# Reworking the SBUF budget of the second half: scratch tiles moved into existing weight and output tags, a third wide weight slot, smaller DMA scratch

A Trainium2 kernel in Tile, reviewed for correctness before it was run.

## The reference

~~~python
import math
import jax, jax.numpy as jnp
from jax import lax
import numpy as np
D_MODEL = 1024
BATCH = 1
SEQ = 2048
DEPTH = 1
N_MIXERS = 4
D_FF = 4 * D_MODEL
RMS_EPS = 1e-6
CONV_KERNEL = 31
SHORT_CONV = 3
FOX_HEADS = 16
FOX_HEAD_DIM = D_MODEL // FOX_HEADS
Q_BLOCK = 128
GLA_HEADS = 4
GLA_DK = D_MODEL // 2
GLA_DV = D_MODEL
GLA_DK_HEAD = GLA_DK // GLA_HEADS
GLA_DV_HEAD = GLA_DV // GLA_HEADS
GLA_GATE_RANK = 16
GLA_TAU = 16.0
GLA_CHUNK = 64
kernel_name = "interleaved_conv_fox_gla_hybrid"
def _layers_of(m):
    return len(range(m, DEPTH, N_MIXERS))
def rms_norm(x, g):
    x32 = x.astype(jnp.float32)
    y = x32 * lax.rsqrt(jnp.mean(x32 * x32, axis=-1, keepdims=True) + RMS_EPS)
    return (y * g.astype(jnp.float32)).astype(x.dtype)
def layer_norm(x, g, b):
    x32 = x.astype(jnp.float32)
    mu = jnp.mean(x32, axis=-1, keepdims=True)
    xc = x32 - mu
    y = xc * lax.rsqrt(jnp.mean(xc * xc, axis=-1, keepdims=True) + RMS_EPS)
    return (y * g.astype(jnp.float32) + b.astype(jnp.float32)).astype(x.dtype)
def conformer_conv(x, w_in, b_in, conv_w, conv_b, ln_g, ln_b, w_out, b_out):
    a, g = jnp.split(x @ w_in + b_in, 2, axis=-1)
    h = a * jax.nn.sigmoid(g)
    h = lax.conv_general_dilated(
        h, conv_w[:, None, :].astype(h.dtype), window_strides=(1,),
        padding=[(CONV_KERNEL - 1, 0)],
        dimension_numbers=("NWC", "WIO", "NWC"),
        feature_group_count=D_MODEL) + conv_b
    h = jax.nn.silu(layer_norm(h, ln_g, ln_b))
    return h @ w_out + b_out
def short_gated_conv(x, w_in, conv_w, w_out):
    S = x.shape[1]
    gate_b, gate_c, h = jnp.split(x @ w_in, 3, axis=-1)
    u = gate_c * h
    up = jnp.pad(u, ((0, 0), (SHORT_CONV - 1, 0), (0, 0)))
    conv = conv_w[0] * up[:, 0:S]
    for k in range(1, SHORT_CONV):
        conv = conv + conv_w[k] * up[:, k:k + S]
    return (gate_b * conv) @ w_out
def forgetting_attention(x, w_qkv, q_g, k_g, w_f, b_f, w_out):
    Bsz, S, _ = x.shape
    q, k, v = jnp.split(x @ w_qkv, 3, axis=-1)
    heads = lambda t: t.reshape(Bsz, S, FOX_HEADS, FOX_HEAD_DIM).transpose(0, 2, 1, 3)
    q = rms_norm(heads(q), q_g)
    k = rms_norm(heads(k), k_g)
    v = heads(v)
    log_f = jax.nn.log_sigmoid((x @ w_f + b_f).astype(jnp.float32))
    c = jnp.cumsum(log_f, axis=1).transpose(0, 2, 1)
    n_blk = S // Q_BLOCK
    qb = q.reshape(Bsz, FOX_HEADS, n_blk, Q_BLOCK, FOX_HEAD_DIM).transpose(2, 0, 1, 3, 4)
    cb = c.reshape(Bsz, FOX_HEADS, n_blk, Q_BLOCK).transpose(2, 0, 1, 3)
    starts = jnp.arange(n_blk, dtype=jnp.int32) * Q_BLOCK
    key_pos = jnp.arange(S, dtype=jnp.int32)
    scale = FOX_HEAD_DIM ** -0.5
    def block(args):
        q_i, c_i, start = args
        s = jnp.einsum("bhqd,bhkd->bhqk", q_i, k).astype(jnp.float32) * scale
        s = s + c_i[..., :, None] - c[:, :, None, :]
        q_pos = start + jnp.arange(Q_BLOCK, dtype=jnp.int32)
        s = jnp.where(key_pos[None, :] <= q_pos[:, None], s, -jnp.inf)
        p = jax.nn.softmax(s, axis=-1)
        return jnp.einsum("bhqk,bhkd->bhqd", p.astype(v.dtype), v)
    o = lax.map(block, (qb, cb, starts))
    o = o.transpose(1, 0, 3, 2, 4).reshape(Bsz, S, D_MODEL)
    return o @ w_out
def gated_linear_attention(x, w_in, w_g1, w_g2, b_g, o_g, w_out):
    Bsz, S, _ = x.shape
    q, k, v, r = jnp.split(x @ w_in, [GLA_DK, 2 * GLA_DK, 2 * GLA_DK + GLA_DV], axis=-1)
    log_a = jax.nn.log_sigmoid(((x @ w_g1) @ w_g2 + b_g).astype(jnp.float32)) / GLA_TAU
    nc = S // GLA_CHUNK
    def chunks(t, dh):
        return t.astype(jnp.float32).reshape(Bsz, nc, GLA_CHUNK, GLA_HEADS, dh).transpose(1, 0, 3, 2, 4)
    qc = chunks(q, GLA_DK_HEAD) * (GLA_DK_HEAD ** -0.5)
    kc = chunks(k, GLA_DK_HEAD)
    vc = chunks(v, GLA_DV_HEAD)
    b = jnp.cumsum(chunks(log_a, GLA_DK_HEAD), axis=-2)
    b_last = b[..., -1:, :]
    q_t = qc * jnp.exp(b)
    k_t = kc * jnp.exp(-b)
    k_dec = kc * jnp.exp(b_last - b)
    causal = jnp.tril(jnp.ones((GLA_CHUNK, GLA_CHUNK), dtype=bool))
    att = jnp.where(causal, jnp.einsum("nbhtd,nbhsd->nbhts", q_t, k_t), 0.0)
    o_intra = jnp.einsum("nbhts,nbhse->nbhte", att, vc)
    def step(state, inp):
        q_i, kd_i, v_i, dl_i = inp
        o_i = jnp.einsum("bhtd,bhde->bhte", q_i, state)
        state = state * jnp.exp(dl_i)[..., None] + jnp.einsum("bhsd,bhse->bhde", kd_i, v_i)
        return state, o_i
    s0 = jnp.zeros((Bsz, GLA_HEADS, GLA_DK_HEAD, GLA_DV_HEAD), jnp.float32)
    _, o_inter = lax.scan(step, s0, (q_t, k_dec, vc, b_last[..., 0, :]))
    o = rms_norm(o_intra + o_inter, o_g)
    o = o.transpose(1, 0, 3, 2, 4).reshape(Bsz, S, GLA_DV).astype(x.dtype)
    return (o * jax.nn.silu(r)) @ w_out
def squared_relu_mlp(x, w1, w2):
    return jnp.square(jax.nn.relu(x @ w1)) @ w2
def setup_inputs(seed: int = 0) -> dict:
    key = jax.random.key(seed)
    ks = iter(jax.random.split(key, 40))
    f32 = jnp.float32
    def nrm(shape, scale):
        return jax.random.normal(next(ks), shape, f32) * scale
    def gain(shape):
        return 1.0 + nrm(shape, 0.05)
    nA, nB, nC, nD = (_layers_of(m) for m in range(N_MIXERS))
    D = D_MODEL
    return {
        "x": nrm((BATCH, SEQ, D), 1.0),
        "mix_norm": gain((DEPTH, D)),
        "mlp_norm": gain((DEPTH, D)),
        "mlp_w1": nrm((DEPTH, D, D_FF), D ** -0.5),
        "mlp_w2": nrm((DEPTH, D_FF, D), D_FF ** -0.5),
        "a_w_in": nrm((nA, D, 2 * D), D ** -0.5),
        "a_b_in": nrm((nA, 2 * D), 0.02),
        "a_conv_w": nrm((nA, CONV_KERNEL, D), CONV_KERNEL ** -0.5),
        "a_conv_b": nrm((nA, D), 0.02),
        "a_ln_g": gain((nA, D)),
        "a_ln_b": nrm((nA, D), 0.02),
        "a_w_out": nrm((nA, D, D), D ** -0.5),
        "a_b_out": nrm((nA, D), 0.02),
        "b_w_in": nrm((nB, D, 3 * D), D ** -0.5),
        "b_conv_w": nrm((nB, SHORT_CONV, D), SHORT_CONV ** -0.5),
        "b_w_out": nrm((nB, D, D), D ** -0.5),
        "c_w_qkv": nrm((nC, D, 3 * D), D ** -0.5),
        "c_q_norm": gain((nC, FOX_HEAD_DIM)),
        "c_k_norm": gain((nC, FOX_HEAD_DIM)),
        "c_w_f": nrm((nC, D, FOX_HEADS), 0.1 * D ** -0.5),
        "c_b_f": 2.0 + nrm((nC, FOX_HEADS), 1.0),
        "c_w_out": nrm((nC, D, D), D ** -0.5),
        "d_w_in": nrm((nD, D, 2 * GLA_DK + 2 * GLA_DV), D ** -0.5),
        "d_w_g1": nrm((nD, D, GLA_GATE_RANK), D ** -0.5),
        "d_w_g2": nrm((nD, GLA_GATE_RANK, GLA_DK), GLA_GATE_RANK ** -0.5),
        "d_b_g": nrm((nD, GLA_DK), 0.02),
        "d_o_norm": gain((nD, GLA_DV_HEAD)),
        "d_w_out": nrm((nD, GLA_DV, D), GLA_DV ** -0.5),
    }
def reference(x, mix_norm, mlp_norm, mlp_w1, mlp_w2,
              a_w_in, a_b_in, a_conv_w, a_conv_b, a_ln_g, a_ln_b, a_w_out, a_b_out,
              b_w_in, b_conv_w, b_w_out,
              c_w_qkv, c_q_norm, c_k_norm, c_w_f, c_b_f, c_w_out,
              d_w_in, d_w_g1, d_w_g2, d_b_g, d_o_norm, d_w_out):
    for i in range(DEPTH):
        m, j = i % N_MIXERS, i // N_MIXERS
        h = rms_norm(x, mix_norm[i])
        if m == 0:
            y = conformer_conv(h, a_w_in[j], a_b_in[j], a_conv_w[j], a_conv_b[j],
                               a_ln_g[j], a_ln_b[j], a_w_out[j], a_b_out[j])
        elif m == 1:
            y = short_gated_conv(h, b_w_in[j], b_conv_w[j], b_w_out[j])
        elif m == 2:
            y = forgetting_attention(h, c_w_qkv[j], c_q_norm[j], c_k_norm[j],
                                     c_w_f[j], c_b_f[j], c_w_out[j])
        else:
            y = gated_linear_attention(h, d_w_in[j], d_w_g1[j], d_w_g2[j], d_b_g[j],
                                       d_o_norm[j], d_w_out[j])
        x = x + y
        x = x + squared_relu_mlp(rms_norm(x, mlp_norm[i]), mlp_w1[i], mlp_w2[i])
    return x
_drawn_inputs = setup_inputs
def setup_inputs(seed=0):
    import zlib
    import numpy as np
    out = dict(_drawn_inputs(seed))
    spreads = {}
    factors = {'a_b_in': 4.834, 'a_conv_b': 2.802, 'a_ln_b': 5.095, 'a_b_out': 3.09}
    for name, (base, spread) in spreads.items():
        noise = np.random.default_rng([zlib.crc32(name.encode()), seed]).standard_normal(out[name].shape)
        drawn = base * np.exp(spread * noise) if base else spread * noise
        out[name] = __import__('jax').numpy.asarray(drawn.astype(out[name].dtype))
    for name, factor in factors.items():
        out[name] = (out[name] * factor).astype(out[name].dtype)
    return out
~~~

## The kernel before

This version passed the check below.

~~~python
from contextlib import ExitStack
import numpy as np
import concourse.bass as bass
import concourse.tile as tile
from concourse import mybir
from concourse._compat import with_exitstack
from concourse.masks import make_identity
F32 = mybir.dt.float32
F32R = mybir.dt.float32r
AF = mybir.ActivationFunctionType
ALU = mybir.AluOpType
PSUM = bass.MemoryType.PSUM
P = 128
D = 1024
S = 2048
F = 4096
TAPS = 31
HALO = TAPS - 1
EPS = 1e-6
T = 512
NB = S // T
KD = D // P
NF = F // P
G = 4
NG = NF // G
WAIT, GAP, LATE = 7, 9, 2
EARLY = 12
N_LD = {"in": 4, "out": 2}
START = ((8, 6), (18, 6))
HT = HALO + T
V_MIX, V_BIN, V_CB, V_LG, V_LB, V_BO, V_MLP = 0, 8, 24, 32, 40, 48, 56
NV = 64
@with_exitstack
def conformer_mlp(ctx: ExitStack, tc, xT, w_in, w_out, w1, w2, vecs, conv_w, outT):
    nc = tc.nc
    pool = lambda name, **k: ctx.enter_context(tc.tile_pool(name=name, **k))
    const = pool("const", bufs=1)
    dram = pool("dram", bufs=1, space=bass.MemoryType.DRAM)
    psl = pool("psl", bufs=1, space=PSUM)
    front = ctx.enter_context(ExitStack())
    acts = sb = front.enter_context(tc.tile_pool(name="sb", bufs=1))
    n_act, n_tmp = 2 * KD, 4
    psp = front.enter_context(tc.tile_pool(name="psp", bufs=5, space=PSUM))
    psc = front.enter_context(tc.tile_pool(name="psc", bufs=2, space=PSUM))
    vec = const.tile([P, NV], F32, name="vec")
    nc.sync.dma_start(vec, vecs)
    cw = const.tile([P, KD, TAPS], F32, name="cw")
    nc.sync.dma_start(cw, conv_w)
    ident = const.tile([P, P], F32, name="ident")
    make_identity(nc, ident)
    nc.vector.tensor_scalar_mul(ident, ident, float(D))
    inv = const.tile([P, P], F32, name="inv")
    nc.vector.memset(inv, 1.0 / D)
    inv_r = const.tile([P, P], F32R, name="inv_r")
    nc.scalar.copy(inv_r, inv)
    mhalf = const.tile([P, NB], F32, name="mhalf")
    nc.gpsimd.memset(mhalf, -0.5)
    def v(col):
        return vec[:, col : col + 1]
    def halves(hl, src, eng):
        nc.scalar.copy(hl[:, 0, :], src)
        eng.tensor_sub(hl[:, 1, :], src, hl[:, 0, :].bitcast(F32))
    def act_tile():
        return acts.tile([P, 2, T], F32R, name="act", tag="act", bufs=n_act)
    def hid_tile():
        return sb.tile([P, 2, T], F32R, name="hid", tag="hid", bufs=2 * G)
    def act_split(src, eng=nc.vector):
        hl = act_tile()
        halves(hl, src, eng)
        return hl
    def hid_split(src, eng=nc.vector):
        hl = hid_tile()
        halves(hl, src, eng)
        return hl
    def raw_w():
        return sb.tile([P, KD * P], F32, name="raw", tag="raw", bufs=2)
    def w_tile():
        return sb.tile([P, 2, KD * P], F32R, name="w", tag="w", bufs=3)
    def load_w2(g, m, eng=nc.vector):
        raw, hl = raw_w(), w_tile()
        nc.sync.dma_start(raw.rearrange("p (s c) -> p s c", s=4), w2[g // 2, m // 4][:, :, g % 2, m // 2 % 2, :])
        halves(hl, raw, eng)
        def w(x, k, a):
            at = (2 * x + k % 2) * 2 * P + k // 2 * P
            return hl[:, a, at : at + P]
        return w
    def load_w(src, eng=nc.vector):
        raw, hl = raw_w(), w_tile()
        nc.sync.dma_start(raw, src)
        halves(hl, raw, eng)
        return lambda k, a: hl[:, a, k * P : (k + 1) * P]
    tasks = []
    def poll():
        for t in list(tasks):
            t[1] -= 1
            while t[1] <= 0:
                n = next(t[0], None)
                if n is None:
                    tasks.remove(t)
                    break
                t[1] = n
    def spawn(gen):
        tasks.append([gen, 1])
        return tasks[-1]
    def finish(t):
        for _ in t[0]:
            pass
        if t in tasks:
            tasks.remove(t)
    def mm(ps, w, xs):
        for k, x in enumerate(xs):
            for i, (a, b) in enumerate(((0, 0), (0, 1), (1, 0))):
                nc.tensor.matmul(
                    ps,
                    lhsT=w(k, a),
                    rhs=x[:, b, :],
                    start=k == 0 and i == 0,
                    stop=k == len(xs) - 1 and i == 2,
                )
            poll()
    def bank():
        return psp.tile([P, T], F32, name="ps", tag="ps")
    def halo_tile():
        return sb.tile([P, HT], F32, name="h", tag="h", bufs=2 * KD)
    def tmp(name, ln=False):
        return sb.tile([P, T], F32, name=name, tag="lt" if ln else "t", bufs=3 if ln else n_tmp)
    def stream(name, src, n=T, tag="st"):
        t = sb.tile([P, HT], F32, name=name, tag=tag, bufs=3)
        nc.sync.dma_start(t[:, :n], src)
        return t[:, :n]
    def x_tile(k, b):
        return stream("xt", xT[k * P : (k + 1) * P, b * T : (b + 1) * T])
    def stat_buf(ln, name, dtype):
        tag, bufs = ("lstat", 3) if ln else ("stat", 4)
        return sb.tile([P, T], dtype, name=name, tag=tag, bufs=bufs)
    class Stats:
        def __init__(self, ln, eng=nc.gpsimd):
            self.ln, self.eng, self.acc = ln, eng, None
        def bank(self):
            return psl.tile([P, T], F32, name="lps", tag="lps")
        def buf(self, name, dtype=F32):
            return stat_buf(self.ln, name, dtype)
        def add(self, k, t, eng=None):
            eng = eng or self.eng
            if k == 0:
                self.acc = t
            elif k == 1:
                out = self.buf("acc")
                eng.tensor_add(out, self.acc, t)
                self.acc = out
            else:
                eng.tensor_add(self.acc, self.acc, t)
        def add_square(self, k, t, eng=None):
            q = tmp("sq", self.ln)
            nc.scalar.activation(q, t, AF.Square)
            self.add(k, q, eng)
        def mean(self):
            with tc.high_priority():
                pm = self.bank()
                nc.tensor.matmul(pm, lhsT=inv, rhs=self.acc, start=True, stop=True)
                out = self.buf("mean")
                nc.scalar.copy(out, pm)
            return out
        def token_rstd(self):
            pv = self.bank()
            for t in range(T // P):
                nc.tensor.matmul(
                    pv[:, t : t + 1],
                    lhsT=self.acc[:, t * P : (t + 1) * P],
                    rhs=inv[:, 0:1],
                    start=True,
                    stop=True,
                )
            with tc.high_priority():
                var = sb.tile([P, T // P], F32, name="var", tag="var", bufs=2)
                nc.vector.tensor_scalar_add(var, pv[:, : T // P], EPS)
                r = sb.tile([P, T // P], F32, name="r", tag="r", bufs=2)
                nc.gpsimd.tensor_tensor(r, var, mhalf, op=ALU.pow)
                rr = sb.tile([P, 2, T // P], F32R, name="rr", tag="rr", bufs=2)
                nc.vector.tensor_copy(rr[:, 0, :], r)
                nc.vector.tensor_sub(rr[:, 1, :], r, rr[:, 0, :].bitcast(F32))
                dg = []
                for i in range(2):
                    dg.append(self.buf("dg", F32R))
                    for t in range(T // P):
                        half = rr[:, i, t : t + 1].bitcast(F32)
                        nc.vector.tensor_scalar_mul(dg[i][:, t * P : (t + 1) * P], ident, half)
            return dg
        def spread(self, dg):
            pr = self.bank()
            for i in range(2):
                nc.tensor.matmul(pr, lhsT=inv_r, rhs=dg[i], start=i == 0, stop=i == 1)
            with tc.high_priority():
                out = self.buf("rstd")
                nc.scalar.copy(out, pr)
            return out
        def rstd(self):
            with tc.high_priority():
                return self.spread(self.token_rstd())
        def rstd_later(self, wait, gap):
            yield wait
            dg = self.token_rstd()
            yield gap
            return self.spread(dg)
    def x_kept(k, b):
        t = halo_tile()[:, :T]
        nc.sync.dma_start(t, xT[k * P : (k + 1) * P, b * T : (b + 1) * T])
        return t
    def scaled(k, x):
        hl = act_tile()
        nc.scalar.mul(hl[:, 0, :], x, v(V_MIX + k))
        nc.vector.scalar_tensor_tensor(
            hl[:, 1, :], x, v(V_MIX + k), hl[:, 0, :].bitcast(F32), ALU.mult, ALU.subtract
        )
        return hl
    def normed(k, x, rs, sp):
        xn = tmp("xn")
        nc.vector.scalar_tensor_tensor(xn, x, v(V_MIX + k), rs, ALU.mult, ALU.mult)
        return sp(xn)
    tails = [const.tile([P, HALO], F32, name=f"tail{j}") for j in range(KD)]
    spill = [[dram.tile([P, HALO + T], F32, name=f"spill{j}_{i}") for i in range(2)] for j in range(KD)]
    conv_out = [[dram.tile([P, T], F32, name=f"conv{j}_{i}") for i in range(2)] for j in range(KD)]
    def glu_weights(j, eng=nc.gpsimd):
        return [load_w(w_in[c], eng) for c in (j, KD + j)]
    def glu_weights_early(j, eng):
        out = []
        for c in (j, KD + j):
            raw = raw_w()
            nc.sync.dma_start(raw, w_in[c])
            hl = [hid_split(raw[:, h * T : (h + 1) * T], eng) for h in range(2)]
            out.append(lambda k, a, hl=hl: hl[k // 4][:, a, k % 4 * P : (k % 4 + 1) * P])
        return out
    def glu_mm(w, xs):
        pa, pg = bank(), bank()
        mm(pa, w[0], xs)
        mm(pg, w[1], xs)
        return pa, pg
    def glu(j, b, pa, pg, rs=None):
        sg = tmp("sg")
        if rs is None:
            nc.scalar.activation(sg, pg, AF.Sigmoid, bias=v(V_BIN + KD + j))
        else:
            nc.vector.tensor_mul(sg, pg, rs)
            nc.scalar.activation(sg, sg, AF.Sigmoid, bias=v(V_BIN + KD + j))
            ar = tmp("ar")
            nc.vector.tensor_mul(ar, pa, rs)
            pa = ar
        keep = b < 2
        h = halo_tile() if keep else sb.tile([P, HT], F32, name="hs", tag="st", bufs=3)
        nc.vector.scalar_tensor_tensor(h[:, HALO : HALO + T], pa, v(V_BIN + j), sg, ALU.add, ALU.mult)
        if b == 0:
            nc.gpsimd.memset(h[:, :HALO], 0.0)
        else:
            nc.scalar.copy(h[:, :HALO], tails[j])
        if b < NB - 1:
            nc.scalar.copy(tails[j], h[:, T : T + HALO])
        if not keep:
            nc.sync.dma_start(spill[j][b - 2], h[:, : HALO + T])
        return h
    def conv(j, h):
        acc = psc.tile([P, T], F32, name="cacc", tag="cacc")
        nc.vector.tensor_scalar(acc, h[:, 0:T], cw[:, j, 0:1], v(V_CB + j), ALU.mult, ALU.add)
        for k in range(1, TAPS):
            out = acc if k < TAPS - 1 else h[:, HALO : HALO + T]
            nc.vector.scalar_tensor_tensor(out, h[:, k : k + T], cw[:, j, k : k + 1], acc, ALU.mult, ALU.add)
        return h[:, HALO : HALO + T]
    def normalised(j, xc, rs):
        y = tmp("y", True)
        nc.vector.tensor_mul(y, xc, rs)
        s = tmp("s", True)
        nc.scalar.activation(s, y, AF.Silu, scale=v(V_LG + j), bias=v(V_LB + j))
        return s
    def conv_kept(hs):
        st = Stats(True)
        for j in range(KD):
            st.add(j, conv(j, hs[j]))
        return st
    def ln_kept(hs, st):
        mu = st.mean()
        for j in range(KD):
            xc = hs[j][:, HALO : HALO + T]
            nc.vector.tensor_sub(xc, xc, mu)
            st.add_square(j, xc, nc.vector)
        rs = st.rstd()
        return [act_split(normalised(j, hs[j][:, HALO : HALO + T], rs)) for j in range(KD)]
    def ln_spilled(i):
        st = Stats(True)
        for j in range(KD):
            c = conv(j, stream("hc", spill[j][i], HT, "hc"))
            st.add(j, c)
            nc.sync.dma_start(conv_out[j][i], c)
        mu = st.mean()
        for j in range(KD):
            c = stream("c", conv_out[j][i], tag="hc")
            nc.vector.tensor_sub(c, c, mu)
            st.add_square(j, c, nc.vector)
            nc.sync.dma_start(conv_out[j][i], c)
        rs = st.rstd()
        for j in range(KD):
            s = normalised(j, stream("xc", conv_out[j][i], tag="hc"), rs)
            nc.sync.dma_start(conv_out[j][i], s)
    def project(b, ss, eng=nc.vector):
        x2, xs = [], []
        st = Stats(False)
        for m in range(KD):
            w = load_w(w_out[m], eng)
            ps = bank()
            mm(ps, w, ss)
            o = halo_tile()[:, :T]
            nc.vector.scalar_tensor_tensor(o, ps, v(V_BO + m), x_tile(m, b), ALU.add, ALU.add)
            x2.append(o)
            st.add_square(m, o)
        def norm():
            rs = yield from st.rstd_later(WAIT, GAP)
            for m in range(KD):
                xn = tmp("xn2")
                nc.vector.scalar_tensor_tensor(xn, x2[m], v(V_MLP + m), rs, ALU.mult, ALU.mult)
                xs.append(act_split(xn))
                yield 1
        return x2, xs, spawn(norm())
    def mlp_up(g, xs, eng=nc.vector):
        hid = [[] for _ in xs]
        for j in range(G):
            w = load_w(w1[g * G + j], eng)
            for i, x in enumerate(xs):
                ps = bank()
                mm(ps, w, x)
                r = tmp("relu")
                nc.scalar.activation(r, ps, AF.Relu)
                s = tmp("s2")
                nc.scalar.activation(s, r, AF.Square)
                hid[i].append(hid_split(s))
        return hid
    def mlp_down(g, blocks, hid, x2, eng=nc.vector):
        for m in range(KD):
            if m % 2 == 0:
                w = load_w2(g, m, eng)
            for i, b in enumerate(blocks):
                ps = bank()
                mm(ps, lambda k, a: w(m % 2, k, a), hid[i])
                nc.vector.tensor_add(x2[i][m], x2[i][m], ps)
                if g == NG - 1:
                    nc.gpsimd.dma_start(outT[m * P : (m + 1) * P, b * T : (b + 1) * T], x2[i][m])
    def mlp(g, blocks, x2, xs, eng=nc.vector):
        mlp_down(g, blocks, mlp_up(g, xs, eng), x2, eng)
    xs, hs = {b: [] for b in range(NB)}, {0: [], 1: []}
    raws, first = [raw_w(), raw_w()], [w_tile(), w_tile()]
    x0 = []
    for k in range(KD):
        x0.append(x_kept(k, 0))
        if k % 4 == 0:
            for i in range(2):
                part = slice(k * P, (k + 4) * P)
                nc.sync.dma_start(raws[i][:, part], w_in[i * KD][:, part])
                halves(first[i][:, :, part], raws[i][:, part], nc.vector)
        xs[0].append(scaled(k, x0[k]))
    ws = [[lambda k, a, hl=hl: hl[:, a, k * P : (k + 1) * P] for hl in first]]
    def start(b, x, out):
        st = Stats(False, nc.vector)
        for k in range(KD):
            st.add_square(k, x[k])
        rs = yield from st.rstd_later(*START[b])
        out.append(rs)
        if b:
            for k in range(KD):
                xs[b].append(normed(k, x[k], rs, act_split))
                yield 1
    rs0 = []
    t0 = spawn(start(0, x0, rs0))
    poll()
    ws.append(glu_weights_early(1, nc.vector))
    x1 = [x_kept(k, 1) for k in range(KD)]
    pss = [glu_mm(ws[0], xs[0])]
    t1 = spawn(start(1, x1, []))
    ws.append(glu_weights_early(2, nc.gpsimd))
    pss.append(glu_mm(ws[1], xs[0]))
    finish(t0)
    hs[0] += [glu(j, 0, *pss[j], rs0[0]) for j in range(2)]
    hs[0].append(glu(2, 0, *glu_mm(ws[2], xs[0]), rs0[0]))
    finish(t1)
    hs[1] += [glu(j, 1, *glu_mm(ws[j], xs[1])) for j in range(3)]
    def late(b, sp):
        st = Stats(False)
        for k in range(KD):
            st.add_square(k, x_tile(k, b))
            yield LATE
        rs = yield from st.rstd_later(WAIT, GAP)
        for k in range(KD):
            xs[b].append(normed(k, x_tile(k, b), rs, lambda t: sp(t, nc.gpsimd)))
            yield LATE
    t2 = spawn(late(2, hid_split))
    for j in range(3, KD):
        w = glu_weights(j)
        hs[0].append(glu(j, 0, *glu_mm(w, xs[0]), rs0[0]))
        if j == 6:
            finish(t2)
            t3 = spawn(late(3, act_split))
        hs[1].append(glu(j, 1, *glu_mm(w, xs[1])))
    finish(t3)
    def glu_late(j):
        w = glu_weights(j)
        for b in (2, 3):
            glu(j, b, *glu_mm(w, xs[b]))
    for j in range(KD - 1):
        glu_late(j)
    ss = ln_kept(hs[0], conv_kept(hs[0]))
    a2, a, t = project(0, ss, nc.gpsimd)
    glu_late(KD - 1)
    finish(t)
    for g in range(4):
        mlp(g, [0], [a2], [a], nc.gpsimd)
    hid = mlp_up(4, [a], nc.gpsimd)
    ss = ln_kept(hs[1], conv_kept(hs[1]))
    b2, b, t = project(1, ss, nc.gpsimd)
    mlp_down(4, [0], hid, [a2], nc.gpsimd)
    finish(t)
    for g in range(5):
        mlp(g, [1], [b2], [b], nc.gpsimd if g == 0 else nc.vector)
    for g in range(5, NG):
        mlp(g, [0, 1], [a2, b2], [a, b])
    for i in range(2):
        ln_spilled(i)
    front.close()
    def reopened(name, stack, **k):
        return stack.enter_context(tc.tile_pool(name=name, bufs=1, reuse_waits="tile", **k))
    psp = reopened("psb", ctx, space=PSUM)
    low, wts, high, mid, top, sb = [reopened(n, ctx) for n in ("low", "wts", "high", "mid", "top", "sb2")]
    taken = [0]
    def act_pair(name="act"):
        n = taken[0] % 14
        taken[0] += 1
        side, pool_, bufs = ("high", high, 6) if n < 6 else ("low", low, 8)
        return pool_.tile([P, 2, 2, T], F32R, name=name, tag=side, bufs=bufs)
    class Split:
        def __init__(self):
            self.pairs = []
        def add(self, src):
            k = len(self.parts())
            if k % 2 == 0:
                self.pairs.append([act_pair(), 0])
            self.pairs[-1][1] += 1
            halves(self.parts()[k], src, nc.vector)
        def add_pair(self, src):
            t = act_pair()
            self.pairs.append([t, 2])
            nc.scalar.copy(t[:, 0], src)
            nc.vector.tensor_sub(t[:, 1], src, t[:, 0].bitcast(F32))
        def parts(self):
            return [t[:, :, i, :] for t, n in self.pairs for i in range(n)]
    def mid_tile(name):
        return mid.tile([P, T], F32, name=name, tag="m", bufs=3)
    def tmp(name, ln=False):
        return mid_tile(name)
    def pair(name):
        return sb.tile([P, 2, T], F32, name=name, tag="pair", bufs=4)
    def stat_buf(ln, name, dtype):
        return sb.tile([P, 2, T], dtype, name=name, tag="pair", bufs=4)[:, 0, :]
    def pair_tile(name):
        return pair(name)[:, 0, :]
    def xbank():
        return psp.tile([P, T], F32, name="px", tag="ps", bufs=3)
    def ybank():
        return psp.tile([P, T], F32, name="py", tag="py", bufs=2)
    def zbank():
        return psp.tile([P, T], F32, name="pz", tag="pz", bufs=2)
    def w_split(src, eng=nc.vector):
        n = src.shape[-1]
        tag, bufs = ("wq", 2) if n == 2 * T else ("wh", 4)
        hl = wts.tile([P, 2, n], F32R, name="w", tag=tag, bufs=bufs)
        nc.scalar.copy(hl[:, 0, :n], src)
        eng.tensor_sub(hl[:, 1, :n], src, hl[:, 0, :n].bitcast(F32))
        return hl
    def raw_wq(src):
        t = top.tile([P, 2 * T], F32, name="rawq", tag="rawq", bufs=4)
        nc.sync.dma_start(t if src.shape == t.shape else t.rearrange("p (k q c) -> p k q c", k=2, q=2), src)
        return t
    def sum_tile(name):
        return mid.tile([P, 2 * T], F32, name=name, tag="s", bufs=2)
    def wide(name, tag="out"):
        return wts.tile([P, 2, T], F32, name=name, tag=tag, bufs=N_LD[tag])
    def loaded(src, name="ld"):
        t = wide(name, "in")
        if len(src.shape) == 2:
            t = t[:, 0, :]
        nc.sync.dma_start(t, src)
        return t
    def product(ps, hl, xs, offs, first=True):
        n = len(xs)
        for k, (off, x) in enumerate(zip(offs, xs)):
            for i, (a, b) in enumerate(((0, 0), (0, 1), (1, 0))):
                nc.tensor.matmul(
                    ps,
                    lhsT=hl[:, a, off : off + P],
                    rhs=x[:, b, :],
                    start=first and k == 0 and i == 0,
                    stop=k == n - 1 and i == 2,
                    skip_group_check=True,
                )
            poll()
    x2_pairs = [[dram.tile([P, 2, T], F32, name=f"x2_{b}_{m}") for m in range(KD // 2)] for b in range(2)]
    def x2d(b, m):
        return x2_pairs[b][m // 4 * 2 + m % 2][:, m // 2 % 2, :]
    def load_plain(src):
        raw = raw_wq(src)
        hl = w_split(raw)
        return lambda k, a: hl[:, a, k * P : (k + 1) * P]
    def project_spilled(b, ss, norm, w0=None):
        st = Stats(False)
        for m in range(KD):
            w = w0 if w0 and m == 0 else load_plain(w_out[m])
            ps = xbank()
            mm(ps, w, ss)
            xt = loaded(xT[m * P : (m + 1) * P, (b + 2) * T : (b + 3) * T], "xt")
            o = wide("x2")[:, 0, :]
            nc.vector.scalar_tensor_tensor(o, ps, v(V_BO + m), xt, ALU.add, ALU.add)
            nc.sync.dma_start(x2d(b, m), o)
            st.add_square(m, o)
        return spawn(norm(st))
    def x_normed(b, m, rs, xn):
        x = loaded(x2d(b, m), "x2")
        nc.vector.scalar_tensor_tensor(xn, x, v(V_MLP + m), rs, ALU.mult, ALU.mult)
        return xn
    HK = KD // 2
    form = {n: Split() for n in ("B11", "B21", "B22", "T1", "T2", "T3", "T4")}
    n0 = [None] * HK
    def norm_first(st):
        rs = yield from st.rstd_later(WAIT, GAP)
        for k in range(HK):
            if k == 0:
                first = act_pair("n0").bitcast(F32)
                n0[:2] = first[:, 0], first[:, 1]
            elif k > 1:
                n0[k] = sum_tile("n0").rearrange("p (y c) -> p y c", y=2)
            for y in range(2):
                form["B11" if y == 0 else "B21"].add(x_normed(0, y * HK + k, rs, n0[k][:, y, :]))
                yield 1
    def norm_second(st):
        rs = yield from st.rstd_later(WAIT, GAP)
        for k in range(HK):
            b11, b21 = n0[k][:, 0, :], n0[k][:, 1, :]
            b12 = x_normed(1, k, rs, mid_tile("n1"))
            t1, t2 = mid_tile("t1"), mid_tile("t2")
            nc.vector.tensor_sub(t1, b12, b11)
            b22 = x_normed(1, HK + k, rs, b11)
            nc.vector.tensor_sub(t2, b22, t1)
            form["T2"].add(t2)
            form["T1"].add(t1)
            yield 4
            nc.vector.tensor_sub(b12, b22, b12)
            form["T3"].add(b12)
            nc.vector.tensor_sub(b21, b21, t2)
            yield 4
        for k in range(HK):
            form["B22"].add(n0[k][:, 0, :])
            form["T4"].add(n0[k][:, 1, :])
            yield 4
    def second_input(i):
        ss = Split()
        for j in range(KD):
            ss.add(loaded(conv_out[j][i], "s"))
        return ss.parts()
    with tc.high_priority():
        w0 = load_plain(w_out[0])
        ss = second_input(0)
    ta = project_spilled(0, ss, norm_first, w0)
    tb = project_spilled(1, second_input(1), norm_second)
    finish(ta)
    NQ = NF // 2
    HIDDEN = ("B11", "B21", "B22", "B12")
    sums_d = dram.tile([P, 4, 2, T], F32, name="sums")
    hid_d = [dram.tile([P, 4, 4, T], F32, name=f"hid_{g}") for g in range(NQ // 4)]
    IN_ORDER = [k * P for k in range(HK)]
    def added(ps, t, out):
        nc.vector.tensor_add(out, ps, t)
        return out
    def squared_relu(c, src=None):
        nc.scalar.activation(c, c if src is None else src, AF.Relu)
        nc.scalar.activation(c, c, AF.Square)
        return c
    class Quad:
        def __init__(self, q):
            self.q, self.early = q, False
        def keep(self, n, t):
            i = HIDDEN.index(n)
            nc.gpsimd.dma_start(hid_d[self.q // 4][:, self.q % 4, i : i + t.shape[1], :], t)
        def product(self, ps, half, n, first=True):
            w, off = half
            product(ps, w, form[n].parts(), [off + k for k in IN_ORDER], first)
        def high(self):
            self.a1 = raw_wq(w1[2 * self.q])
            self.x = xbank()
        def split_high(self):
            w = w_split(self.a1)
            self.w11, self.w12 = (w, 0), (w, T)
        def sums(self):
            a2 = raw_wq(w1[2 * self.q + 1])
            a11, a12, a21, a22 = self.a1[:, :T], self.a1[:, T:], a2[:, :T], a2[:, T:]
            self.s = sum_tile("s")
            s2, s1 = self.s[:, :T], self.s[:, T:]
            nc.vector.tensor_add(s1, a21, a22)
            nc.vector.tensor_sub(s2, s1, a11)
            nc.vector.tensor_sub(a21, a11, a21)
            self.s4, self.a2, self.s2 = a12, a2, s2
        def split_sums(self):
            w = w_split(self.s)
            self.ws2, self.ws1 = (w, 0), (w, T)
        def split_low(self):
            self.ws3 = w_split(self.a2[:, :T]), 0
        def split_last(self):
            nc.vector.tensor_sub(self.s4, self.s4, self.s2)
            self.ws4 = w_split(self.s4), 0
            self.w22 = w_split(self.a2[:, T:]), 0
        def p1(self):
            self.product(self.x, self.w11, "B11")
            self.c1 = pair_tile("p1")
            nc.scalar.copy(self.c1, self.x)
        def p2(self):
            y = ybank()
            self.product(y, self.w12, "B21")
            self.ca = wide("ca", "in")
            squared_relu(added(y, self.c1, self.ca[:, 0, :]))
        def leave(self):
            self.early = dram.tile([P, T], F32, name=f"p1_{self.q}")
            nc.gpsimd.dma_start(self.early, self.c1)
            self.keep("B11", self.ca[:, :1, :])
        def resume(self):
            self.high()
            self.ca = wide("ca", "in")
            self.c1 = self.ca[:, 1, :]
            nc.sync.dma_start(self.c1, self.early)
            if self.q < 4:
                nc.sync.dma_start(self.ca[:, 0, :], hid_d[0][:, self.q, 0, :])
        def copied(self, ps, name):
            t = pair_tile(name)
            if self.early:
                return added(ps, self.c1, t)
            nc.scalar.copy(t, ps)
            return t
        def p6(self):
            self.product(self.x, self.ws2, "T2", first=bool(self.early))
            self.u2 = self.copied(self.x, "u2")
        def p5(self):
            self.z = zbank()
            self.product(self.z, self.ws1, "T1")
            self.c5 = self.copied(self.z, "p5")
        def p7(self):
            self.product(self.x, self.ws3, "T3", first=False)
            self.cb = wide("cb")
            squared_relu(added(self.x, self.c5, self.cb[:, 0, :]))
        def p3(self):
            self.product(self.z, self.ws4, "B22", first=False)
            squared_relu(added(self.z, self.u2, self.cb[:, 1, :]))
            self.keep("B22", self.cb)
        def p4(self):
            self.product(self.x, self.w22, "T4", first=False)
            c21 = self.ca[:, 1, :]
            if self.early:
                squared_relu(added(self.x, self.c1, c21))
            else:
                squared_relu(c21, self.x)
            if self.early:
                self.keep("B21", self.ca[:, 1:, :])
            else:
                self.keep("B11", self.ca)
            if self.q < 4:
                t1, t2, t3 = [mid_tile(n) for n in ("h1", "h2", "h3")]
                nc.gpsimd.tensor_sub(t1, self.cb[:, 1, :], self.ca[:, 0, :])
                nc.gpsimd.tensor_sub(t2, self.cb[:, 0, :], t1)
                nc.gpsimd.tensor_sub(t3, self.cb[:, 0, :], self.cb[:, 1, :])
                for i, t in enumerate((t2, t3)):
                    nc.gpsimd.dma_start(sums_d[:, self.q, i, :], t)
    def hidden(g, out):
        raws = []
        for k in range(0, 4, 2):
            raw = {}
            for n in ("B11", "B21", "T2", "B22", "T3") if g == 0 else HIDDEN:
                if n in ("B11", "B12", "T2"):
                    raw[n] = wide("ld", "in")
                elif n == "T3":
                    raw[n] = wide("ld")
                else:
                    raw[n] = wts.tile([P, 2, T], F32, name="ld", tag="wh", bufs=4)
                if n in HIDDEN:
                    src = hid_d[g][:, k : k + 2, HIDDEN.index(n), :]
                else:
                    src = sums_d[:, k : k + 2, int(n == "T3"), :]
                nc.sync.dma_start(raw[n], src)
            raws.append(raw)
        out.update({n: Split() for n in form})
        def split(n, t):
            for r in raws:
                out[n].add_pair(r[t])
        def sub(t, a, b):
            for r in raws:
                if t not in r:
                    r[t] = pair("t2")
                nc.vector.tensor_sub(r[t], r[a], r[b])
        yield
        if g == 0:
            split("B11", "B11")
            yield
            split("B21", "B21")
            yield
            split("T2", "T2")
            sub("B21", "B21", "T2")
            sub("T2", "B22", "T2")
            yield
            split("T1", "T2")
            yield
            split("T3", "T3")
            yield
            split("B22", "B22")
            yield
            split("T4", "B21")
            yield
            return
        split("B11", "B11")
        sub("B11", "B12", "B11")
        yield
        split("B21", "B21")
        sub("T2", "B22", "B11")
        yield
        split("T2", "T2")
        yield
        split("T1", "B11")
        sub("B12", "B22", "B12")
        yield
        split("T3", "B12")
        sub("B21", "B21", "T2")
        yield
        split("B22", "B22")
        yield
        split("T4", "B21")
        yield
    quads = [Quad(q) for q in range(NQ)]
    for u in quads[:EARLY]:
        u.high()
        u.split_high()
        u.p1()
        u.p2()
        u.leave()
    finish(tb)
    last, h = None, {}
    for u in quads:
        if u.early:
            u.resume()
            u.sums()
        else:
            u.high()
            u.split_high()
            u.sums()
            u.p1()
        if last:
            last.p3()
        u.split_sums()
        if not u.early:
            u.p2()
        u.split_low()
        u.p6()
        u.split_last()
        if last:
            last.p4()
        u.p5()
        u.p7()
        last = u
    coming = hidden(0, h)
    for _ in range(6):
        next(coming)
    last.p3()
    next(coming)
    last.p4()
    next(coming)
    def blocks(g, o):
        a11, a12, a21, a22 = [raw_wq(w2[g, o][:, i]) for i in range(4)]
        s1, s2 = sum_tile("s1"), sum_tile("s2")
        yield w_split(a11)
        yield w_split(a12)
        nc.vector.tensor_add(s1, a21, a22)
        nc.vector.tensor_sub(s2, s1, a11)
        yield w_split(s2)
        nc.vector.tensor_sub(a21, a11, a21)
        yield w_split(s1)
        nc.vector.tensor_sub(a12, a12, s2)
        yield w_split(a21)
        yield w_split(a12)
        yield w_split(a22)
    def both(tiles, hs, w, first=True):
        for i, ps in enumerate(tiles):
            product(ps, w, hs.parts(), [k // 2 * T + i * 2 * P + k % 2 * P for k in range(4)], first)
    steps = NG // 2
    for g in range(steps):
        end = g == steps - 1
        coming, later = iter(()), {}
        for o in range(2):
            if o == 1 and not end:
                coming = hidden(g + 1, later)
                next(coming)
            def base(x, n):
                t = wide("x2")
                nc.sync.dma_start(t, x2_pairs[n][2 * o + x])
                return t
            def kept(ts, name, x, n):
                t = pair(name)
                x2 = base(x, n) if end else None
                for i, ps in enumerate(ts):
                    if end:
                        nc.vector.tensor_add(t[:, i, :], ps, x2[:, i, :])
                    else:
                        nc.scalar.copy(t[:, i, :], ps)
                return t
            def out(x, n, t, ts=()):
                for i, ps in enumerate(ts):
                    nc.vector.tensor_add(t[:, i, :], ps, t[:, i, :])
                if not end:
                    nc.gpsimd.dma_start(x2_pairs[n][2 * o + x], t, accum_op=ALU.add)
                    return
                for i in range(2):
                    m = 4 * o + 2 * i + x
                    nc.sync.dma_start(outT[m * P : (m + 1) * P, (n + 2) * T : (n + 3) * T], t[:, i, :])
            ws = blocks(g, o)
            px, py, pz = [[f() for _ in range(2)] for f in (xbank, ybank, zbank)]
            w = [next(ws) for _ in range(3)]
            both(px, h["B11"], w[0])
            p1 = kept(px, "p1", 0, 0)
            w.append(next(ws))
            next(coming, None)
            both(py, h["B21"], w[1])
            out(0, 0, p1, py)
            w.append(next(ws))
            next(coming, None)
            both(px, h["T2"], w[2], first=False)
            u2 = kept(px, "u2", 0, 1)
            w.append(next(ws))
            next(coming, None)
            both(pz, h["T1"], w[3])
            p5 = kept(pz, "p5", 1, 1)
            w.append(next(ws))
            next(coming, None)
            both(px, h["T3"], w[4], first=False)
            out(1, 1, p5, px)
            next(coming, None)
            both(pz, h["B22"], w[5], first=False)
            out(0, 1, u2, pz)
            next(coming, None)
            both(px, h["T4"], w[6], first=False)
            out(1, 0, kept(px, "c", 1, 0))
            next(coming, None)
        h = later
def _tiles(w, group, side=1):
    k, m = w.shape
    t = w.reshape(k // (group * P), group, P, m // (side * P), side, P).transpose(0, 3, 2, 4, 1, 5)
    return np.ascontiguousarray(t.reshape(k // (group * P), m // (side * P), P, side * group * P))
def _cols(a):
    return a.reshape(-1, P).T
def kernel(**inputs):
    import concourse.bacc as bacc
    from concourse.bass_utils import run_bass_kernel_spmd
    a = {k: np.asarray(v) for k, v in inputs.items()}
    arrays = {
        "xT": np.ascontiguousarray(a["x"][0].T),
        "w_in": _tiles(a["a_w_in"][0], KD)[0],
        "w_out": _tiles(a["a_w_out"][0], KD)[0],
        "w1": _tiles(a["mlp_w1"][0], KD)[0],
        "w2": np.ascontiguousarray(
            a["mlp_w2"][0].reshape(NG // 2, 2, 2, 2, P, 2, 2, 2, P).transpose(0, 5, 4, 7, 3, 1, 6, 2, 8)
        ).reshape(NG // 2, 2, P, 4, 2, 2, 2 * P),
        "vecs": np.ascontiguousarray(
            np.concatenate(
                [
                    _cols(a[n][0])
                    for n in ("mix_norm", "a_b_in", "a_conv_b", "a_ln_g", "a_ln_b", "a_b_out", "mlp_norm")
                ],
                axis=1,
            )
        ),
        "conv_w": np.ascontiguousarray(a["a_conv_w"][0].reshape(TAPS, KD, P).transpose(2, 1, 0)),
    }
    nc = bacc.Bacc("TRN2", target_bir_lowering=False, num_devices=1, dynamic_dma_scratch_size=4096)
    args = [
        nc.dram_tensor(f"in_{n}", x.shape, mybir.dt.from_np(x.dtype), kind="ExternalInput").ap()
        for n, x in arrays.items()
    ]
    args.append(nc.dram_tensor("outT", (D, S), F32, kind="ExternalOutput").ap())
    with tile.TileContext(nc) as tc:
        conformer_mlp(tc, *args)
    r = run_bass_kernel_spmd(nc, [{f"in_{n}": x for n, x in arrays.items()}], core_ids=[0])
    return np.ascontiguousarray(r.results[0]["outT"].T)[None]
~~~

## The change

The change makes room for a third 8 KiB slot of tag "wq", so that splitting the next wide weight block can run further ahead of the matmuls. It pays for the slot by removing the three-slot "m" scratch tag and halving the dynamic DMA scratch to 2048 bytes. The temporaries that lived in "m" move to tags that already exist: squares and the `norm_second` temporaries go to "wh", and the hidden-sum temporaries of the first four quads go to the "out" tiles. The arithmetic is unchanged.

~~~diff
--- before.py
+++ after.py
@@ -446,12 +446,10 @@
             nc.scalar.copy(t[:, 0], src)
             nc.vector.tensor_sub(t[:, 1], src, t[:, 0].bitcast(F32))
         def parts(self):
             return [t[:, :, i, :] for t, n in self.pairs for i in range(n)]
-    def mid_tile(name):
-        return mid.tile([P, T], F32, name=name, tag="m", bufs=3)
     def tmp(name, ln=False):
-        return mid_tile(name)
+        return wts.tile([P, 2, T], F32, name=name, tag="wh", bufs=4)[:, 0, :]
     def pair(name):
         return sb.tile([P, 2, T], F32, name=name, tag="pair", bufs=4)
     def stat_buf(ln, name, dtype):
         return sb.tile([P, 2, T], dtype, name=name, tag="pair", bufs=4)[:, 0, :]
@@ -464,9 +462,9 @@
     def zbank():
         return psp.tile([P, T], F32, name="pz", tag="pz", bufs=2)
     def w_split(src, eng=nc.vector):
         n = src.shape[-1]
-        tag, bufs = ("wq", 2) if n == 2 * T else ("wh", 4)
+        tag, bufs = ("wq", 3) if n == 2 * T else ("wh", 4)
         hl = wts.tile([P, 2, n], F32R, name="w", tag=tag, bufs=bufs)
         nc.scalar.copy(hl[:, 0, :n], src)
         eng.tensor_sub(hl[:, 1, :n], src, hl[:, 0, :n].bitcast(F32))
         return hl
@@ -537,10 +535,10 @@
     def norm_second(st):
         rs = yield from st.rstd_later(WAIT, GAP)
         for k in range(HK):
             b11, b21 = n0[k][:, 0, :], n0[k][:, 1, :]
-            b12 = x_normed(1, k, rs, mid_tile("n1"))
-            t1, t2 = mid_tile("t1"), mid_tile("t2")
+            b12 = x_normed(1, k, rs, tmp("n1"))
+            t1, t2 = tmp("t1"), tmp("t2")
             nc.vector.tensor_sub(t1, b12, b11)
             b22 = x_normed(1, HK + k, rs, b11)
             nc.vector.tensor_sub(t2, b22, t1)
             form["T2"].add(t2)
@@ -662,9 +660,9 @@
                 self.keep("B21", self.ca[:, 1:, :])
             else:
                 self.keep("B11", self.ca)
             if self.q < 4:
-                t1, t2, t3 = [mid_tile(n) for n in ("h1", "h2", "h3")]
+                t1, t2, t3 = [wide(n)[:, 0, :] for n in ("h1", "h2", "h3")]
                 nc.gpsimd.tensor_sub(t1, self.cb[:, 1, :], self.ca[:, 0, :])
                 nc.gpsimd.tensor_sub(t2, self.cb[:, 0, :], t1)
                 nc.gpsimd.tensor_sub(t3, self.cb[:, 0, :], self.cb[:, 1, :])
                 for i, t in enumerate((t2, t3)):
@@ -874,9 +872,9 @@
             )
         ),
         "conv_w": np.ascontiguousarray(a["a_conv_w"][0].reshape(TAPS, KD, P).transpose(2, 1, 0)),
     }
-    nc = bacc.Bacc("TRN2", target_bir_lowering=False, num_devices=1, dynamic_dma_scratch_size=4096)
+    nc = bacc.Bacc("TRN2", target_bir_lowering=False, num_devices=1, dynamic_dma_scratch_size=2048)
     args = [
         nc.dram_tensor(f"in_{n}", x.shape, mybir.dt.from_np(x.dtype), kind="ExternalInput").ap()
         for n, x in arrays.items()
     ]
~~~

## The check

The check is the build for the chip, then a run in the instruction-level simulator with its race detector on. The run must end, and the outputs must be finite and agree with the reference within bounds. The ways it can end:

A. it passes
B. a data race: two accesses to the same memory (SBUF, PSUM or DRAM) that nothing orders, a PSUM bank conflict among them
C. a semaphore race: a wait that different increments can meet, or an increment or clear that is not ordered with a wait and can change what the wait sees
D. deadlock or hang: instructions wait on each other for ever, whether the build finds the cycle, the simulator stops, or the run times out
E. NaN or inf turns up in an output or on the way
F. wrong values: finite, but they differ from the reference by more than the check allows
G. a read of memory that was never written or still holds another tile's data, or an access out of bounds
H. the build refuses the kernel: no space, an operand or instruction that the hardware rules do not allow, or a check of the builder such as low-precision accumulation
I. the chip stops the program with an error

## The review, before the run

**Space.** Per partition, "wq" grows by 8 KiB. Tag "m" returns 3 × 2 KiB, and the scratch returns 2 KiB if its size is counted per partition. The later pools come to:
- low 64 KiB, high 48 KiB
- wts 64 KiB (wq 24, wh 16, in 16, out 8)
- mid 8 KiB, top 16 KiB, sb2 about 16 KiB

With about 4 KiB of constants and 2 KiB of scratch, this is about 222 KiB. The Trainium skill's SBUF page gives 224 KiB active. The total equals the old one, so an out-of-space refusal is unlikely.

**DMA scratch.** The gpsimd DMAs move 128 partitions with runs of 2 or 4 KiB, so each engine needs a few tens of descriptors at most. At 16 bytes each, 2048 bytes should hold them. A small doubt remains for the accumulating DMA.

**Names and closures.** No call to `mid_tile` remains. `Stats.add_square` picks up the rebound `tmp`. `mid` is still used by `sum_tile`.

**Tag "wh", 4 slots.** In `project_spilled`, `add_square` holds at most the first square (as `acc`) and the second. `norm_second` holds `n1`, `t1`, `t2`. All three are released by instructions issued before the next trip's first writes, so four slots are looser than the old three. The early quads use only "wq" through `split_high`. `finish(tb)` ends `norm_second` before `split_low` and `split_last` take "wh" slots. This is safe.

**Tag "wq", 3 slots.** Only a slot is added, so there is no new wait.

**Tag "out", 2 slots.** This place deserves the least trust. `N_LD = {"in": 4, "out": 2}` is unchanged and `wide(name, tag="out")` defaults to it. In `p7`, `self.cb = wide("cb")` already takes one slot. `p4` for `self.q < 4` then does:

`t1, t2, t3 = [wide(n)[:, 0, :] for n in ("h1", "h2", "h3")]`

The three subtractions then follow:
1. `nc.gpsimd.tensor_sub(t1, self.cb[:, 1, :], self.ca[:, 0, :])`: cb holds one slot and t1 takes the other. Both slots are now full.
2. `nc.gpsimd.tensor_sub(t2, self.cb[:, 0, :], t1)`: t2 needs a slot at this first write. The instruction reads both cb and t1, so neither can be released before it has run.
3. `nc.gpsimd.tensor_sub(t3, self.cb[:, 0, :], self.cb[:, 1, :])`: this also reads cb, so cb lives even longer.

Instruction 2 therefore needs three live "out" tiles where two exist, and it waits for a slot that only its own completion can free. Reordering cannot help, because even with t3 out of the way cb, t1 and t2 must coexist. Slicing `[:, 0, :]` does not help either, since each `wide` call is its own 4 KiB tile. The old code put h1 to h3 in "m" with three slots, separate from cb.

The path is reached. `quads` has 16 entries, and quad 0's `last.p4()` runs in the trip for quad 1, with `q == 0`. The early quads take the `q < 4` block as well, because it does not depend on `self.early`. Earlier "out" users (the "x2" tiles of `project_spilled`) are finished by then, so nothing else matters to the count. The scheduler should find the cycle during the build, before any simulation.

**Races and PSUM.** No bank use changed, and all orderings are generated from tile accesses. DRAM tiles and their readers are as before.

**Numerics and uninitialised reads.** The same operations run on the same operands. Only the written half of each widened scratch tile is read.

Chances: A 3%, B 1%, C 0%, D 91%, E 0%, F 1%, G 1%, H 3%, I 0%.

Forecast: D

## The result

The version deadlocked.

~~~text
DeadlockException: Deadlock detected!
Tile h2_10846 (needed by I-10849, InstTensorTensor from kernel.py::666) is waiting for a slot of tag 'out' of pool 'wts' (bufs=2); all of that tag's slots are held by cb_10770, h1_10845.
Tile ca_11216 (needed by I-11217, InstDMACopy from kernel.py::628) is waiting for a slot of tag 'in' of pool 'wts' (bufs=4); all of that tag's slots are held by ca_10777, ca_10887, ca_10997, ca_11107.
Tile w_11046 (needed by I-11047, InstTensorCopy from kernel.py::468) is waiting for a slot of tag 'wh' of pool 'wts' (bufs=4); all of that tag's slots are held by w_10826, w_10936, w_11025, w_11043.
Tile pz_11073 (needed by I-11074, InstMatmult from kernel.py::489) is waiting for a slot of tag 'pz' (without tag= or offset=, a tile's tag is its name) of pool 'psb' (bufs=2); all of that tag's slots are held by pz_10853, pz_10963.
Tile px_11106 (needed by I-11137, InstMatmult from kernel.py::489) is waiting for a slot of tag 'ps' of pool 'psb' (bufs=3); all of that tag's slots are held by px_10776, px_10886, px_10996.
Tile u2_11040 (needed by I-11041, InstTensorTensor from kernel.py::572) is waiting for a slot of tag 'pair' of pool 'sb2' (bufs=4); all of that tag's slots are held by p5_10866, p5_10976, u2_10820, u2_10930.
Tile rawq_11218 (needed by I-11219, InstDMACopy from kernel.py::473) is waiting for a slot of tag 'rawq' (without tag= or offset=, a tile's tag is its name) of pool 'top' (bufs=4); all of that tag's slots are held by rawq_11000, rawq_11104, rawq_11109, rawq_11213.
If the tiles on a line above must be live at the same time, raise bufs= for their tag or give some of them another tag.
  line 882, in kernel: with tile.TileContext(nc) as tc:
~~~

## The repair

A later version passed the same check. Against the failing version:

~~~diff
--- before.py
+++ after.py
@@ -661,7 +661,7 @@
             else:
                 self.keep("B11", self.ca)
             if self.q < 4:
-                t1, t2, t3 = [wide(n)[:, 0, :] for n in ("h1", "h2", "h3")]
+                t1, t2, t3 = [tmp(n) for n in ("h1", "h2", "h3")]
                 nc.gpsimd.tensor_sub(t1, self.cb[:, 1, :], self.ca[:, 0, :])
                 nc.gpsimd.tensor_sub(t2, self.cb[:, 0, :], t1)
                 nc.gpsimd.tensor_sub(t3, self.cb[:, 0, :], self.cb[:, 1, :])
~~~

## Why

**The fault.** `wide(name, tag="out")` gives every call its own tile in tag "out" of pool "wts". `N_LD = {"in": 4, "out": 2}` gives that tag two slots. The change turned

`t1, t2, t3 = [mid_tile(n) for n in ("h1", "h2", "h3")]`

into `[wide(n)[:, 0, :] for n in ("h1", "h2", "h3")]`. Before, the three tiles were in tag "m" with three slots, a tag that `cb` did not use. Now they share two slots with `self.cb = wide("cb")`. The slice `[:, 0, :]` uses half of a tile but still occupies a whole slot.

**Code order.** In quad 0's own trip, `p7` writes `cb` first, and that takes one slot. In quad 1's trip, `last.p3()` fills the other half of `cb`. After `u.split_last()`, `last.p4()` reaches the `q < 4` block.
1. The first subtraction writes `t1` and takes the second slot.
2. The second, `nc.gpsimd.tensor_sub(t2, self.cb[:, 0, :], t1)`, needs a slot for its output and reads both tiles that hold the slots.

Neither holder can be released before instruction 2 has run, and instruction 2 cannot run without a slot. The third subtraction reads `cb` again.

This is the message's first `Tile` line: `h2_10846` waits, and the slots are `held by cb_10770, h1_10845`. The block cannot complete on any trip, and tiles of one tag are first written in code order. So the trip that stalls is the first, quad 0, and `cb_10770` is quad 0's.

**The other six lines follow from it.** Quad 1's `cb` comes after `h2` and `h3` in code order, so it gets no slot either. `p7` of quad 1 therefore cannot write `added(self.x, self.c5, self.cb[:, 0, :])`, and its `x` bank, its `ca` and its `p5` tile stay held. `p3` of quad 1 also writes `cb`, so its `z` bank and `u2` stay held. The last weight split of quad 1 waits for `p4`. The quads behind it pile up until "in", "wh", "pz", "ps", "pair" and "rawq" are full. The held `ca` tiles, spaced 110 numbers apart, fit one per quad. Following the tool's general advice to raise `bufs=` on those six tags would not free `h2`.

**The repair.** Its one changed line takes the three tiles with `tmp(n)`, which is tag "wh" with four slots. `cb` now shares "out" only with other `cb` tiles and other `wide` users, so the cycle through `cb` and `h1` is gone.

"wh" is also shared, so it needs its own count. Ahead of `h1` in code order are quad 1's three splits from `split_low` and `split_last`. `h1` can take the fourth slot once the product at the head of the same `p4` has used up quad 0's last split. `h2` then waits for a split to be used up. The `ws3` split is read by the matmuls of quad 1's `p7`, which do not read `h2`, so it can be released. `h1` is released after the second subtraction and leaves room for `h3`.

The repair removes the cycle itself and silences nothing. The later version passed with only that line different. The third "wq" slot, the `tmp` change for squares and `norm_second`, and the scratch of 2048 bytes all stayed, so none of them is enough to cause the deadlock.

**Not settled.** Raising "out" to three slots would also break this particular cycle by count, but it costs 4 KiB per partition; not run. Whether the moved tiles cost speed through waits in "wh" is not shown.

## On a chip

Nothing reaches the chip: the tool message comes from the build, raised at the `with tile.TileContext(nc) as tc:` line, so no program exists to run. The cycle is nevertheless real in the code's own slot counts, since three tiles must be live in two slots, and is not an over-strict check. What a program forced past it would do is not shown.

## The review in hindsight

The review was right, in letter and in cause. The deciding step was counting live tiles at one instruction rather than per tag in general: "Instruction 2 therefore needs three live "out" tiles where two exist, and it waits for a slot that only its own completion can free." The tool's first `Tile` line names exactly that waiter, `h2`, and exactly those two holders, `cb` and `h1`.

Two further steps held up. It noted that slicing `[:, 0, :]` does not make the tile smaller in slots. It also checked that the block is reached for early quads, so the fault could not hide behind `self.early`.

Its doubts about space and the 2048-byte scratch were closed by the later version, which passed with both unchanged. No real flaw stands out. It did not trace how the stall spreads to the other tags, but that was not needed for the forecast.

## What to carry to other kernels

When temporaries move into a tag that other tiles use, find the single instruction with the most operands in that tag. Count its output together with every tile of that tag that it reads and every earlier tile of that tag whose remaining readers must wait for it; that number must not exceed `bufs`. A slice of a larger tile still takes a full slot. In a long deadlock report, start at the line whose waiter itself reads the tiles that hold the slots, since the other lines may only be work piled up behind it.
